# A change to a kernel

A Trainium2 kernel in raw Bass. Each change is traced through the code before it is run; then its result is given, and at the end why.

## The inputs

From the reference program:

~~~python
D_MODEL = 1024
BATCH = 1
SEQ = 1024
DEPTH = 1
SSM_WIDTH = D_MODEL // 2
SSM_GROUP = 16
SSM_GROUPS = SSM_WIDTH // SSM_GROUP
SSM_STATE = 64
N_HEADS = 8
HEAD_DIM = 64
ATTN_WIDTH = N_HEADS * HEAD_DIM
KV_DIM = HEAD_DIM
IDX_HEADS = 4
IDX_DIM = 64
INDEX_TOPK = 256
Q_BLOCK = 128
N_BRANCH = 2
D_FF = -(-8 * D_MODEL // (3 * 256)) * 256
RMS_EPS = 1e-6
DT_MIN = 1e-3
DT_MAX = 1e-1
IN_SIZES = (SSM_WIDTH, ATTN_WIDTH, KV_DIM, KV_DIM, IDX_HEADS * IDX_DIM, IDX_DIM, IDX_HEADS, N_BRANCH * D_MODEL)
IN_COLS = sum(IN_SIZES)
IN_SPLITS = tuple(int(s) for s in np.cumsum(IN_SIZES)[:-1])
DEPTH_2 = 2
SSD_HEAD_DIM = 64
SSD_WIDTH = D_MODEL
SSD_HEADS = SSD_WIDTH // SSD_HEAD_DIM
SSD_GROUPS = 4
SSD_STATE = 128
SSD_CONV = 4
SSD_CHUNK = 128
SSD_CONV_CH = SSD_WIDTH + 2 * SSD_GROUPS * SSD_STATE
DA_QK_DIM = 64
DA_V_DIM = 128
DA_HEADS = D_MODEL // DA_V_DIM
DA_QK_WIDTH = DA_HEADS * 2 * DA_QK_DIM
DA_WIDTH = DA_HEADS * DA_V_DIM
REL_BUCKETS = 32
REL_MAX_DIST = 128
def setup_inputs(seed=0):
    out = dict(first_inputs(seed))
    for name, value in second_inputs(seed + 1).items():
        if name != "x":
            out[name + "_2"] = value
    return out
def setup_inputs(seed=0):
    import zlib
    import numpy as np
    out = dict(_drawn_inputs(seed))
    spreads = {}
    factors = {'norm1_g': 3.127,
     'A_re': 8.0,
     'B_re': 3.105,
     'B_im': 3.172,
     'C_re': 3.15,
     'C_im': 3.205,
     'b_glu': 8.0,
     'q_norm_g': 8.0,
     'k_norm_g': 8.0,
     'idx_k_norm_g': 6.019}
    for name, (base, spread) in spreads.items():
        noise = np.random.default_rng([zlib.crc32(name.encode()), seed]).standard_normal(out[name].shape)
        drawn = base * np.exp(spread * noise) if base else spread * noise
        out[name] = __import__('jax').numpy.asarray(drawn.astype(out[name].dtype))
    for name, factor in factors.items():
        out[name] = (out[name] * factor).astype(out[name].dtype)
    return out
~~~

## The kernel

This version passes the check below. Parts that the changes do not touch are left out, as marked.

~~~python
from contextlib import ExitStack
import numpy as np
import concourse.bass as bass
from concourse import mybir
from concourse.alu_op_type import AluOpType as ALU
F32 = mybir.dt.float32
F32R = mybir.dt.float32r
U32 = mybir.dt.uint32
ACT = mybir.ActivationFunctionType
AX = mybir.AxisListType
P = 128
L = 1024
D = 1024
TT = L // P
KD = D // P
NC = 512
EPS = 1e-6
DMA = 16
HUGE = 1e30
class Place:
# ... lines 21 to 28 left out
        for place in self.cleared:
# ... lines 30 to 46 left out
    def sb(self, name, shape, dt=F32, side="left"):
        return self.ctx.enter_context(self.nc.sbuf_tensor(f"{self.tag}_{name}", shape, dt, side=side))
    def ps(self, name, shape, dt=F32):
        return self.ctx.enter_context(self.nc.psum_tensor(f"{self.tag}_{name}", shape, dt))
# ... lines 51 to 68 left out
        self.start, self.per = self.base + self.n, per
# ... lines 70 to 92 left out
def make_identity(nc, ident):
    with Place(nc, "id") as pl:
        zero = pl.sem("zeroed")
        made = pl.sem("made")
        with nc.Block(no_gpsimd_drain=True) as block:
            @block.gpsimd
            def _(pool):
                pool.memset(ident[:, :], 0.0).then_inc(zero, 1)
# ... lines 101 to 104 left out
class FirstChunk:
# ... lines 106 to 109 left out
        assert sum(src.shape[1] for src in loads) == cols
    def load(self, eng, sem):
        at = 0
        for src in self.loads:
            n = src.shape[1]
            eng.dma_start(self.raw[:, :, at:at + n], src.rearrange("(k p) n -> p k n", p=P)).then_inc(sem, DMA)
            at += n
class FirstItems:
    def __init__(self, nc, tag, AT, W, n=2, room=None, shared=None):
        self.n, self.AT, self.W = n, AT, W
        self.spare_sa, self.spare_sw = [], []
        self.place = pl = Place(nc, tag).__enter__()
# ... lines 122 to 134 left out
    def load(self, eng):
        for i in range(self.n):
            eng.dma_start(self.a[:, i, :], self.AT[i * P:(i + 1) * P, 0:NC]).then_inc(self.loaded[i], DMA)
            eng.dma_start(self.w[:, i, :], self.W[i * P:(i + 1) * P, :]).then_inc(self.loaded[i], DMA)
# ... lines 139 to 151 left out
class FirstTiles:
    def __init__(self, AT, W, place, raw_a, raw_w, flat):
        self.n, self.AT, self.W = len(raw_a), AT, W
        self.place, self.flat = place, flat
# ... lines 156 to 159 left out
        self.loaded = [place.sem(f"item_loaded{i}") for i in range(n)]
        self.rounded = place.sem("item_rounded")
        self.split = place.sem("item_split")
    def load(self, eng):
        for i in range(self.n):
            eng.dma_start(self.a[i], self.AT[i * P:(i + 1) * P, 0:NC]).then_inc(self.loaded[i], DMA)
            eng.dma_start(self.w[i], self.W[i * P:(i + 1) * P, 0:NC]).then_inc(self.loaded[i], DMA)
# ... lines 167 to 185 left out
KH = KD // 2
# ... lines 187 to 190 left out
    order = [(name, c) for c in range(2) for name in ("P1", "P2")]
# ... lines 192 to 195 left out
class SevenProducts:
# ... lines 197 to 210 left out
        self.second = begun.w[:, :, :].rearrange("p a n -> p (a n)").rearrange("p (k n) -> p k n", k=KD)
        self.third = self.y[:, 0:2, :].rearrange("p a n -> p (a n)").rearrange("p (k n) -> p k n", k=KD)
        self.w_ld = [pl.sem(f"chunk_loaded{s}") for s in range(2)]
        self.loads, self.order = loads, product_order(chunks)
    def feature(self, p, k):
        return self.y[:, p * HT:(p + 1) * HT, k * P:(k + 1) * P]
    def weights(self, c):
        return self.raw if c % 2 == 0 else self.second if c == 1 else self.third
# ... lines 219 to 229 left out
    def load(self, eng, sem):
        for u, src in enumerate(self.loads):
            eng.dma_start(self.raw[:, :, u * P:(u + 1) * P], src.rearrange("(k p) n -> p k n", p=P)).then_inc(sem, DMA)
# ... lines 233 to 243 left out
def input_norm(nc, tag, x, g, XT, ident, pre, ss):
    with Place(nc, tag) as pl:
# ... lines 246 to 264 left out
        with nc.Block(no_gpsimd_drain=True) as block:
# ... lines 266 to 275 left out
            def _(act):
# ... lines 277 to 294 left out
                act.wait_ge(pre_ld, len(pre.loads) * DMA)
# ... lines 296 to 348 left out
class StateSpace:
# ... lines 350 to 367 left out
    def load(self, eng):
        n = 3 * S_J
        eng.dma_start(self.small[:, 0:3, :], self.src[:, 0:n].rearrange("p (a j) -> p a j", a=3)).then_inc(self.loaded, DMA)
        eng.dma_start(self.BC[:, :, :, :], self.src[:, n:].rearrange("p (a j c) -> p a j c", a=4, c=S_CH)).then_inc(self.loaded, DMA)
# ... lines 372 to 387 left out
def first_projection(nc, tag, XT, segments, pre, ss, kept):
    G, B = 8, 4
    chunks = []
# ... lines 391 to 399 left out
    with Place(nc, tag) as pl:
# ... lines 401 to 407 left out
        out_st = [pl.sem(f"out_stored{b}") for b in range(B)]
# ... lines 409 to 419 left out
        with nc.Block(no_gpsimd_drain=True) as block:
            @block.sync
            def _(sp):
                def load(c):
                    seg, col, width = chunks[c]
                    if c >= 2:
                        sp.wait_ge(split, c - 1)
                    sp.dma_start(raw[:, :, :width], seg[0].rearrange("(k p) n -> p k n", p=P)[:, :, col:col + width]).then_inc(w_ld, DMA)
# ... lines 428 to 559 left out
            def _(pe):
                for i in range(N):
# ... lines 562 to 567 left out
                    split_product(pe, acc[:, i % B, :width], lambda p, k: XT[:, p, k, g * P:(g + 1) * P],
# ... lines 569 to 584 left out
                pl.clear_left(pool)
                link = Link(pool, pool_chain)
                pool.wait_ge(powers, 1)
                for s in range(S_T):
                    ss.cmul(pool, link, (Wn[:, 0, :, s, :], Wn[:, 1, :, s, :]), (cB[:, 0, :, :], cB[:, 1, :, :]),
                            [wide_of(q) for q in pw(S_T - 1 - s)], shape, at0=ss.half)
# ... lines 591 to 597 stand in the diff
    N = NP * KP
    NS, R = 4, 8
    final = XT is None
    F0 = begun.n
    items = [(name, k) for name in REDUCED for k in range(KP)]
# ... lines 603 to 613 stand in the diff
    loads = [0] * N
    for j in range(F0, N):
        loads[j] = 1 + (items[j][0] in ("P1", "P2", "P4")) + 2 * len(early_at.get(j, [])) + (j in late_at) + (j in part_at)
    with Place(nc, tag) as pl:
        y = pl.sb("y", [P, TT, D])
        sq = pl.sb("sq", [P, D]) if room is None else room
# ... lines 620 to 625 left out
        if spare is None:
            spare = pl.sb("sa3", [P, 2, NC], F32R), pl.sb("sw3", [P, 2, NC], F32R)
        sa, sw = begun.sa + [spare[0]], begun.sw + [spare[1]]
        long, short = list(long), list(short)
        extra = 3 * KP - 2 * F0 + 2 * R - len(long) - len(short)
        if extra > 0:
            long += tiles_of(pl.sb("tiles", [P, extra * NC]))
        RA2, RA3 = ([(short or long).pop(0) for _ in range(KP)] for _ in range(2))
        RA = list(begun.a) + [long.pop(0) for _ in range(F0, KP)]
        ring_w = list(begun.w) + [long.pop(0) for _ in range(F0, R)]
        ring_a = [long.pop(0) for _ in range(R)]
# ... lines 637 to 654 left out
        out_st = pl.store_sem("out_stored")
# ... lines 656 to 665 left out
        def rows(k, second):
            return slice((second * KP + k) * P, (second * KP + k + 1) * P)
        def tokens(k, second, late):
            return AT[rows(k, second), late * NC:(late + 1) * NC]
        def weights(name, k):
            if name in ("P1", "P2"):
                return W[rows(k, name == "P2"), 0:NC]
            if name == "P3":
                return W[rows(k, 1), NC:D]
            q = MADE.index(name)
            return TW[k * P:(k + 1) * P, q * NC:(q + 1) * NC]
        def operands(i):
            name, k = items[i]
            s = (i - F0) % R
            return {"P1": RA[k], "P2": ring_a[s], "P6": RA[k], "P5": RA2[k], "P7": RA3[k], "P3": RA[k],
                    "P4": ring_a[s]}[name], ring_w[s]
        def wait_loaded(eng, j):
            eng.wait_ge(item_ld[(j - F0) % R], sum(loads[j % R if j % R >= F0 else j % R + R:j + 1:R]) * DMA)
        def wait_split(eng, name, k):
            if place[name, k] < F0:
                eng.wait_ge(begun.split, place[name, k] + 1)
            else:
                eng.wait_ge(split, place[name, k] + 1 - F0)
        def wait_used(eng, i):
            if i % KP == KP - 1:
                eng.wait_ge(summed, HT * (i // KP + 1))
            else:
                eng.wait_ge(used, i + 1 - i // KP)
        def added_to(name, t):
            return HT * REDUCED.index(name) + t + 1
        with nc.Block(no_gpsimd_drain=True) as block:
            @block.sync
            def _(sp):
# ... lines 699 to 725 stand in the diff
                    if j == place["P7", KP // 2]:
                        if final:
                            sp.dma_start(gb[:, :], g.partition_broadcast(P)).then_inc(g_ld, DMA)
                        else:
                            sp.dma_start(gc[:, :], g.rearrange("(k p) -> p k", p=P),
                                         allow_slow_non_contiguous=True).then_inc(g_ld, DMA)
                    if not final and j == place["P4", 6]:
                        sp.wait_ge(s4, KP)
                        pre.load(sp, pre_ld)
            @block.tensor
            def _(pe):
                for i, (name, k) in enumerate(items):
# ... lines 738 to 742 left out
                    for t in range(HT):
                        if k == 0 and REDUCED.index(name) >= 2:
                            pe.wait_ge(added, added_to(REDUCED[REDUCED.index(name) - 2], t))
                        mm = split_product(pe, acc[:, b, t, :], lambda q, _: sa[s][:, q, t * P:(t + 1) * P],
                                           lambda q, _: sw[s][:, q, :], range(1),
                                           start=k == 0 and name in ("P1", "P2", "P5"), stop=k == KP - 1, skip=True)
                        if k == KP - 1:
                            mm.then_inc(summed, 1)
                    if k < KP - 1:
# ... lines 752 to 765 left out
            def _(act):
                def square(n, t, cols, row, wait):
# ... lines 768 to 770 left out
                    act.activation(sq[:, 0:cols.stop - cols.start], y[:, t, cols], ACT.Square,
                                   accum_out=st[:, row, t:t + 1]).then_inc(squared, 1)
# ... lines 773 to 779 left out
                for i, (name, k) in enumerate(items):
# ... lines 781 to 791 left out
                    if not final and name == "P4" and k >= KP - PARTS:
                        q = k - (KP - PARTS)
                        if q == 0:
                            act.wait_ge(pre_ld, len(pre.loads) * DMA)
                        at = slice(q * KQ, (q + 1) * KQ)
                        act.activation(pre.ws[:, 0, at, :], pre.raw[:, at, :], ACT.Copy).then_inc(pre_hi, 1)
# ... lines 798 to 815 left out
            def _(dve):
                def add(name, t):
                    b, late, right = INTO[name]
                    part = y[:, late * HT + t, right * NC:(right + 1) * NC]
                    if t == 0 and name in ("P1", "P6", "P5", "P4"):
                        wait_loaded(dve, part_of[late, right])
                    dve.wait_ge(summed, HT * REDUCED.index(name) + t + 1)
                    if name in ("P2", "P7", "P3"):
                        dve.wait_ge(added, added_to({"P2": "P1", "P7": "P5", "P3": "P6"}[name], t))
                    dve.tensor_tensor(part, acc[:, b, t, :], part, ALU.add).then_inc(added, 1)
                def token_sums(k):
                    wait_loaded(dve, early_of[k])
                    wait_split(dve, "P1", k)
                    dve.tensor_tensor(RA2[k], RA3[k], RA2[k], ALU.add).then_inc(s1, 1)
                    dve.tensor_tensor(RA3[k], RA3[k], RA[k], ALU.subtract)
                    dve.wait_ge(s1, k + 1)
                    dve.tensor_tensor(RA[k], RA2[k], RA[k], ALU.subtract).then_inc(s2, 1)
                def last_token_sum(k):
                    wait_loaded(dve, late_of[k])
                    wait_split(dve, "P6", k)
                    dve.tensor_tensor(RA[k], RA2[k], RA[k], ALU.subtract).then_inc(s4, 1)
# ... lines 837 to 919 left out
def reduce_tokens_seven(nc, tag, AT, W, res, out, g, begun, turns, X7, W_next):
# ... lines 921 to 924 left out
    F0 = begun.n
    with Place(nc, tag) as pl:
# ... lines 927 to 946 left out
        out_st = [pl.store_sem(f"out_stored{q}") for q in range(2)]
# ... lines 948 to 953 left out
        late = pl.sem("second_half_moved")
# ... lines 955 to 965 left out
        def tokens(a):
            return a.rearrange("p (t n) -> p t n", t=HT)
# ... lines 968 to 972 left out
        with nc.Block(no_gpsimd_drain=True) as block:
            @block.sync
            def _(sp):
                if F0:
                    sp.wait_ge(begun.split, F0)
                for i in range(F0, N):
# ... lines 979 to 982 left out
                    sp.dma_start(a[:, s, :], AT[k * P:(k + 1) * P, p * NC:(p + 1) * NC]).then_inc(ld[s], DMA)
                    sp.dma_start(w[:, s, :], W[k * P:(k + 1) * P, :]).then_inc(ld[s], DMA)
# ... lines 985 to 988 left out
                for u, v in enumerate(W_next):
                    sp.dma_start(X7.second[:, :, u * P:(u + 1) * P], v.rearrange("(k p) n -> p k n", p=P)).then_inc(X7.w_ld[1], DMA)
# ... lines 991 to 1022 left out
            def _(act):
# ... lines 1024 to 1036 left out
                def move_late(i):
                    k = LATE[i]
                    act.wait_ge(turned, KD + i + 1)
                    act.activation(feature(1, k), tokens(pT[:, k, :]), ACT.Copy, scale=gc[:, k:k + 1]).then_inc(late, 1)
                    if k >= KH:
                        act.activation(X7.moving("B22", 0, k - KH), pT[:, k, :], ACT.Copy, scale=gc[:, k:k + 1]).then_inc(b22, 1)
                for i in range(N):
# ... lines 1044 to 1054 left out
                    if p and 2 <= k < 2 + len(PRE):
                        name, src, slot = PRE[k - 2]
                        if k == 2:
                            act.wait_ge(pre_ld, len(X7.loads) * DMA)
                        if name in SUMS:
                            act.wait_ge(pre_sum, {"P6": 2, "P5": 3, "P7": 1}[name])
# ... lines 1061 to 1074 left out
            def _(dve):
# ... lines 1076 to 1123 left out
                for j in range(KH):
                    r11, r12, r22 = feature(0, j), feature(1, j), feature(1, j + KH)
                    dve.wait_ge(late, 2 * j + 2)
# ... lines 1127 to 1130 left out
                    dve.scalar_tensor_tensor(X7.moving("B22", 1, j), pT[:, j + KH, :], gc[:, j + KH:j + KH + 1],
                                             X7.moving("B22", 0, j).bitcast(F32), ALU.mult, ALU.subtract).then_inc(b22_lo, 1)
            @block.gpsimd
            def _(pool):
# ... lines 1135 to 1138 left out
                for i in range(N):
# ... lines 1140 to 1144 left out
                    if i == F0:
                        pool.dma_start(y[:, :, :], res.rearrange("(t p) n -> p t n", p=P)).then_inc(res_ld, DMA)
# ... lines 1147 to 1150 left out
                    if p and 2 <= k < 6:
                        if k == 2:
                            pool.wait_ge(pre_ld, len(X7.loads) * DMA)
                        else:
                            pool.wait_ge(pre_sum, k - 2)
                        X7.add(pool, X7.raw, k - 2).then_inc(pre_sum, 1)
# ... lines 1157 to 1159 left out
def swiglu_up(nc, tag, X7, Wg, Wu, hT, begun, outputs):
    chunks = Wg.shape[1] // P
    order = X7.order
    at = {key: i for i, key in enumerate(order)}
    R = X7.RING
# ... lines 1165 to 1168 left out
    with Place(nc, tag) as pl:
# ... lines 1170 to 1172 left out
        blocks = [(W, TW, k) for W, TW in outputs for k in range(W.shape[0] // P // 2)]
        room = [X7.y[:, 3 + 2 * s:5 + 2 * s, :].rearrange("p a n -> p (a n)").rearrange("p (a n) -> p a n", a=4) for s in range(2)]
# ... lines 1175 to 1180 left out
        b_st = [pl.store_sem(f"block_sums_stored{s}") for s in range(2)]
# ... lines 1182 to 1198 left out
        out_st = [pl.store_sem(f"out_stored{s}") for s in range(2)]
# ... lines 1200 to 1202 left out
        def tokens(a):
            return a.rearrange("p (t n) -> p t n", t=HT)
# ... lines 1205 to 1213 left out
        with nc.Block(no_gpsimd_drain=True) as block:
            @block.sync
            def _(sp):
                def load_blocks(b):
                    W, _, k = blocks[b]
                    KP = W.shape[0] // P // 2
                    if b >= 2:
                        sp.wait_ge(b_st[b % 2], b // 2 * DMA)
                    for q in range(2):
                        sp.dma_start(room[b % 2][:, 2 * q:2 * q + 2, :].rearrange("p a n -> p (a n)"),
                                     W[(q * KP + k) * P:(q * KP + k + 1) * P, :]).then_inc(b_ld[b % 2], DMA)
                def store_sums(b):
                    _, TW, k = blocks[b]
                    sp.wait_ge(b_made, 4 * (b + 1))
                    sp.dma_start(TW[k * P:(k + 1) * P, :], room[b % 2][:, :, :].rearrange("p a n -> p (a n)")).then_inc(b_st[b % 2], DMA)
                for c in range(2, chunks):
                    sp.wait_ge(split, turn[at["P3", c - 2]])
                    for u, v in enumerate((Wgv, Wuv)):
                        sp.dma_start(X7.weights(c)[:, :, u * P:(u + 1) * P], v[:, :, c * P:(c + 1) * P]).then_inc(w_ld[c % 2], DMA)
# ... lines 1233 to 1277 left out
            def _(act):
                def round_operand(i):
# ... lines 1280 to 1283 left out
                    if c and name in SUMS:
                        act.wait_ge(added, 4 * c + {"P6": 2, "P5": 3, "P7": 1, "P3": 4}[name] - 4)
# ... lines 1286 to 1288 left out
                def round_difference(name, j):
                    if name in made:
                        act.wait_ge(made[name], j + 1)
                    act.activation(tokens(X7.moving(name, 0, j)), difference(name, j), ACT.Copy).then_inc(made_hi[name], 1)
# ... lines 1293 to 1297 left out
                def keep_first(c):
                    act.wait_ge(summed, at["P1", c] + 1)
# ... lines 1300 to 1338 left out
            def _(dve):
# ... lines 1340 to 1348 left out
                def next_sums(c, some):
# ... lines 1350 to 1352 left out
                    for q in some:
                        if q:
                            dve.wait_ge(added, 4 * c - 4 + q)
                        X7.add(dve, X7.weights(c), q).then_inc(added, 1)
# ... lines 1357 to 1366 left out
                dve.wait_ge(summed, at["P2", 0] + 1)
# ... lines 1368 to 1385 left out
                for i, (name, c) in enumerate(order):
# ... lines 1387 to 1415 left out
                    turn_of = ("P6", "P5", "P7", "P4", "P3").index(name) if name in ("P6", "P5", "P7", "P4", "P3") else None
# ... lines 1417 to 1419 left out
                    if (name, c) == ("P7", chunks - 1):
                        begun.subtract(dve)
            @block.gpsimd
            def _(pool):
                for j in range(KH):
                    split_difference(pool, "T3", j)
                pl.clear_left(pool)
                for c in range(chunks):
                    pool.wait_ge(h0, c + 1)
                    pool.dma_start(hT[c * P:(c + 1) * P, 0:NC], gate0[:, :]).then_inc(out_st[0], DMA)
                    pool.wait_ge(gate1_out, c + 1)
# ... lines 1431 to 1437 stand in the diff
    with Place(nc, tag) as pl:
        raw = first_raw.rearrange("p (t k) n -> p t k n", t=2)
        w = pl.sb("w", [P, 2, 2, KS, D], F32R)
        y = pl.sb("y", [P, 2, 2, KS, L], F32R)
        g = pl.sb("g", [P, 2, 2, NC])
        part = pl.sb("part", [P, 2, 2, NC])
# ... lines 1444 to 1453 left out
        out_st = [pl.sem(f"out_stored{s}") for s in range(2)]
# ... lines 1455 to 1530 left out
A_H, A_D = 8, 64
# ... lines 1532 to 1538 left out
def sparse_prepare(nc, tag, p1, gains, F, V, wi, ident, ss, kept):
    R = WI0 + I_H - Q0
    NH = A_H + 2
    B = 4
    with Place(nc, tag) as pl:
        row = pl.sb("row", [P, 2, R])
# ... lines 1545 to 1561 left out
        stored = pl.sem("features_stored")
# ... lines 1563 to 1565 left out
        out_st = [pl.sem(f"scan_stored{b}") for b in range(B)]
        with nc.Block(no_gpsimd_drain=True) as block:
            @block.sync
            def _(sp):
                def rows(t):
                    if t >= 2:
                        sp.wait_ge(scaled, t - 1)
                    sp.dma_start(row[:, t % 2, :], p1[t * P:(t + 1) * P, Q0:Q0 + R]).then_inc(ld[t % 2], DMA)
# ... lines 1574 to 1642 left out
            def _(dve):
                link = Link(dve, chain)
                for t in range(TT):
# ... lines 1646 to 1655 left out
                    for q0, n, c, o in ((0, A_H, 0, 0), (A_H, 1, K0 - Q0, 4), (A_H, 1, K0 - Q0, 4.5),
                                        (A_H + 1, 1, KI0 - Q0, 7), (A_H + 1, 1, KI0 - Q0, 7.5)):
                        dst = xs[:, s, :, :].rearrange("p a b -> p (a b)")[:, int(o * P):int(o * P) + n * A_D]
# ... lines 1659 to 1665 left out
                    dve.tensor_tensor(F[:, :, t * P:(t + 1) * P], pT[:, s, :, :],
                                      gc[:, :].unsqueeze(2).to_broadcast([P, 8, P]), ALU.mult).then_inc(stored, 1)
            @block.tensor
            def _(pe):
# ... lines 1670 to 1683 left out
                for t in range(TT):
                    pe.wait_ge(scaled, t + 1)
                    if t >= 2:
                        pe.wait_ge(stored, t - 1)
# ... lines 1688 to 1701 left out
def masks_and_gates(nc, tag, F, wi, M, XT, Wg, gT, constants):
    FIRST = TOPK // P
    CW, G, B = 2 * P, 4, 4
    chunks = Wg.shape[1] // CW
    blocks = list(range(FIRST, TT))
# ... lines 1707 to 1716 left out
    with Place(nc, tag) as pl:
# ... lines 1718 to 1729 left out
        value, probe, enough, level = (word[:, i, :] for i in range(4))
# ... lines 1731 to 1738 left out
        counted = pl.sem("signs_summed")
# ... lines 1740 to 1750 left out
        out_st = [pl.sem(f"out_stored{b}") for b in range(B)]
# ... lines 1752 to 1759 left out
        with nc.Block(no_gpsimd_drain=True) as block:
            @block.sync
            def _(sp):
                def load(c):
                    sp.dma_start(w[:, c % 2, :, :], Wv[:, :, c * CW:(c + 1) * CW]).then_inc(w_ld[c % 2], DMA)
# ... lines 1765 to 1779 left out
            def _(pe):
# ... lines 1781 to 1791 left out
                for c in range(chunks):
                    s = c % 2
                    pe.wait_ge(split, c + 1)
                    for g in range(G):
# ... lines 1796 to 1798 left out
                        split_product(pe, g_acc[:, i % B, :], lambda p, k: ws[:, s, p, k, m * P:(m + 1) * P],
                                      lambda p, k: XT[:, p, k, h * NC:(h + 1) * NC], range(KD)).then_inc(summed, 1)
# ... lines 1801 to 1841 left out
            def _(dve):
# ... lines 1843 to 1856 left out
                for i in range(ROUNDS):
                    if i == 0:
                        dve.tensor_copy(probe, value).then_inc(probed, 1)
                    else:
                        dve.tensor_tensor(probe, value, bits[:, i - 1:i].to_broadcast([P, NB]), ALU.bitwise_xor).then_inc(probed, 1)
# ... lines 1862 to 1883 left out
                for b in ON_ACT:
                    far, up = rel[:, 0, 0:width[b]], rel[:, 1, 0:width[b]]
# ... lines 1886 to 1937 left out
def attend_and_scan(nc, tag, F, V, M, ident, yT, p1, prm, kept, ysT, W_ssm, ahead):
# ... lines 1939 to 1943 left out
    place = {}
# ... lines 1945 to 1954 left out
        S = pl.sb("S", [P, 3, L])
# ... lines 1956 to 1995 left out
        out_st = [pl.store_sem(f"out_stored{q}") for q in range(2)]
# ... lines 1997 to 2405 left out
H2, P2, G2, N2 = 16, 64, 4, 128
X2 = H2 * P2
# ... lines 2408 to 2410 left out
D_H, D_QK, D_V = 8, 64, 128
# ... lines 2412 to 2420 left out
def even_inputs(nc, tag, XT, pre, rest, Wx, Wqk, qkT, Wdt, cw, cb, ident, bcT, xbt, rel_bias, one_hot, skew, far, lam, lam_src, mixer):
    G, B = 8, 4
    chunks = [(W, dst, func, i * NC) for W, dst, func in rest for i in range(W.shape[1] // NC)]
# ... lines 2424 to 2428 left out
    order = [("P1", 0), ("P2", 0)]
# ... lines 2430 to 2433 left out
    R = 5
    FEATURES = X2 // P
    with Place(nc, tag) as pl:
# ... lines 2437 to 2465 left out
        blocks = {"B11": XT[:, :, 0:KH, 0:NC], "B21": XT[:, :, KH:KD, 0:NC], "B12": XT[:, :, 0:KH, NC:L], "B22": XT[:, :, KH:KD, NC:L],
# ... lines 2467 to 2479 left out
        out_st = [pl.store_sem(f"out_stored{b}") for b in range(B)]
# ... lines 2481 to 2493 left out
        row = pl.sem("row_summed")
# ... lines 2495 to 2504 left out
        whole = pl.sem("features_put_together")
# ... lines 2506 to 2523 left out
        PARTS_AT = {"C11": 0, "C22": 1, "C21": 2, "C12": 3}
# ... lines 2525 to 2542 left out
        with nc.Block(no_gpsimd_drain=True) as block:
# ... lines 2544 to 2906 left out
            def _(pool):
# ... lines 2908 to 2932 left out
                def store_parts(c, which):
                    W, col = pairs_of[c]
                    b, n, up, late = PARTS_AT[which], part_no(c, which), which[1] == "2", which[2] == "2"
# ... lines 2936 to 2942 left out
                for i in range(NA):
                    W, dst, func, col = chunks[i // G]
# ... lines 2945 to 2976 left out
class MixerStart:
# ... lines 2978 to 2981 left out
        self.place = pl = Place(nc, tag).__enter__()
# ... lines 2983 to 2998 left out
    def load(self, sp):
        for k, src in self.parameters:
            sp.dma_start(self.hd[:, k, :], src.partition_broadcast(P)).then_inc(self.loaded, DMA)
# ... lines 3002 to 3058 left out
        self.place = pl = Place(nc, tag).__enter__()
# ... lines 3060 to 3089 left out
def ssd_mixer(nc, tag, mixer, attention, xbt, bcT, z, norm_w, ident, yT):
# ... lines 3091 to 3093 left out
    with Place(nc, tag) as pl:
# ... lines 3095 to 3142 left out
        out_st = [pl.sem(f"out_stored{s}") for s in range(2)]
# ... lines 3144 to 3148 left out
        with nc.Block(no_gpsimd_drain=True) as block:
# ... lines 3150 to 3194 left out
            def _(pool):
# ... lines 3196 to 3203 left out
                pool.tensor_copy(unit[:, :], ident[:, :]).then_inc(rounded, 1)
# ... lines 3205 to 3207 left out
                for c in range(NCH):
# ... lines 3209 to 3213 left out
                    pool.tensor_tensor(heads(XD[:, :]), heads(X[c % NS][:, 0:X2]), bc64(hd[:, 3, :]), ALU.mult).then_inc(xk, 1)
# ... lines 3215 to 3337 left out
            def _(dve):
# ... lines 3339 to 3354 left out
                def mean(c):
                    dve.wait_ge(sq, c + 1)
                    dve.tensor_scalar(sm[:, c % 2, 1:2], sm[:, c % 2, 0:1], 1.0 / X2, EPS, ALU.mult, ALU.add).then_inc(mn, 1)
# ... lines 3358 to 3403 left out
def diff_attend(nc, tag, start, far, lam, subln, ident, flip, yT, begun):
    N = 2 * TT
    with Place(nc, tag) as pl:
# ... lines 3407 to 3410 left out
        S = pl.sb("S", [P, 2, 2, L])
        E = pl.sb("E", [P, 2, 2, L])
        W = pl.sb("W", [P, 2, L])
# ... lines 3414 to 3449 left out
        out_st = pl.store_sem("out_stored")
# ... lines 3451 to 3455 left out
        with nc.Block(no_gpsimd_drain=True) as block:
# ... lines 3457 to 3488 left out
            def _(pe):
# ... lines 3490 to 3553 left out
                pe.wait_ge(kept, D_H * TT + 2)
# ... lines 3555 to 3632 left out
            def _(act):
# ... lines 3634 to 3671 left out
                def body(h, s, r, first, last):
                    if first:
                        act.wait_ge(near_ld, D_H * DMA)
# ... lines 3675 to 3690 left out
                        if k == BIAS_STEP and not last:
                            set_bias(h + 1, 1 - s)
                        if k == 4 and last:
                            begun.round(act)
                heads(act, body)
                keep(D_H - 1, 1, TT - 1)
# ... lines 3697 to 3703 stand in the diff
HALVES = [P >> (i + 1) for i in range(LEVELS)]
SUBS = LEVELS + 2
HP = P // 2
def level_masks():
    s = np.arange(P)[:, None]
    parts = []
    for h in HALVES:
        b, t = np.divmod(np.arange(HP), h)
        for later in (1, 0):
            q = b * 2 * h + later * h + t
            parts.append((s // (2 * h) == q[None, :] // (2 * h)) & (s % (2 * h) // h == 1 - later))
    parts.append(s == np.arange(P)[None, :])
    return np.concatenate(parts, axis=1).astype(np.uint16)
def odd_recurrence(nc, tag, XT, W, lower, masks, norm_w, ident, yT, pre, begun, KE):
    C = TT
    CW = 2 * P
    CHUNKS = 2 * R_H
    MW = 2 * LEVELS * HP + P
    Wv = W.rearrange("(k p) n -> p k n", p=P)
    def qf_chunk(h):
        return 0 if h == 0 else 2 * h - 1
    def ig_chunk(h):
        return 2 * h + 2 if h < R_H - 1 else CHUNKS - 1
    def head_of(o):
        if o == 0:
            return 0, 0
        if o == CHUNKS - 1:
            return 1, R_H - 1
        return (0, (o + 1) // 2) if o % 2 else (1, (o - 2) // 2)
    def fill_of(n, j):
        if j < 4:
            return 4 * qf_chunk(n + 1) + j if n + 1 < R_H else None
# ... lines 3736 to 3738 left out
    turns = {}
# ... lines 3740 to 3747 left out
    with Place(nc, tag) as pl:
# ... lines 3749 to 3754 left out
        Q = pl.sb("Q", [P, 2, L])
        F = pl.sb("F", [P, 3, L])
        V = pl.sb("V", [P, 2, C, R_D])
        G = pl.sb("G", [P, 2, C, R_D])
# ... lines 3759 to 3762 left out
        AT = pl.sb("AT", [P, 2, C, P])
# ... lines 3764 to 3809 left out
        out_st = pl.store_sem("out_stored")
# ... lines 3811 to 3820 left out
        def items(step, begin=None):
# ... lines 3822 to 3826 left out
        with nc.Block(no_gpsimd_drain=True) as block:
            @block.sync
            def _(sp):
                def load(o):
                    what, h = head_of(o)
                    if o >= 2:
                        sp.wait_ge(split, o - 1)
                    for i in range(2):
                        col = (2 * what + i) * R_W + h * R_D
                        sp.dma_start(raw[:, :, i * P:(i + 1) * P], Wv[:, :, col:col + P]).then_inc(w_ld, DMA)
# ... lines 3837 to 3843 left out
                def step(n, j):
# ... lines 3845 to 3848 left out
                    if Cs and j == 6:
                        sp.wait_ge(tm, turns["O", n - 2, 1] + 1)
# ... lines 3851 to 3855 left out
                        if n == R_H:
                            sp.wait_ge(summed, 4 * CHUNKS)
                            sp.wait_ge(tr, turns["K", R_H - 1, 1] + 1)
# ... lines 3859 to 3861 left out
            def _(pe):
# ... lines 3863 to 3886 left out
                def step(n, j):
# ... lines 3888 to 3912 left out
                    if B:
                        i = m * C + j
                        if j == 0:
                            pe.wait_ge(moved, 4 * ig_chunk(m) + 4)
                            pe.wait_ge(at, m * SUBS + SUBS)
                            pe.wait_ge(tm, turns["K", m, 1] + 1)
# ... lines 3919 to 3937 left out
            def _(dve):
# ... lines 3939 to 3969 left out
                def step(n, j):
# ... lines 3971 to 4009 left out
                    if B:
# ... lines 4011 to 4018 left out
                        if j == 0 and m >= 2:
                            dve.wait_ge(tr, turns["O", m - 2, 1] + 1)
# ... lines 4021 to 4027 left out
            def _(act):
# ... lines 4029 to 4031 left out
                def evict(g):
# ... lines 4033 to 4035 left out
                    if what == 0:
# ... lines 4037 to 4042 left out
                        dst = Q[:, h % 2, half * NC:(half + 1) * NC] if q < 2 else F[:, h % 3, half * NC:(half + 1) * NC]
                        act.activation(dst, acc[:, g % 2, :], ACT.Copy).then_inc(moved, 1)
# ... lines 4045 to 4051 left out
                def move(key, dst):
                    k = turns[key]
                    act.wait_ge(tr, k + 1)
                    if key[0] == "O":
                        act.activation(dst[:, 0::2, :], pK[:, 0::2, :], ACT.Copy, scale=nw[:, :])
                        act.activation(dst[:, 1::2, ::-1], pK[:, 1::2, :], ACT.Copy, scale=nw[:, :]).then_inc(tm, 1)
                    else:
                        act.activation(dst, pK[:, :, :], ACT.Copy).then_inc(tm, 1)
# ... lines 4060 to 4116 left out
            def _(pool):
# ... lines 4118 to 4127 left out
                def begin():
                    pool.memset(AT[:], 0.0).then_inc(zeroed, 1)
# ... lines 4130 to 4141 left out
                def step(n, j):
# ... lines 4143 to 4146 left out
                    if A and j == 0:
                        if n:
                            pool.wait_ge(tr, turns["K", n - 1, 1] + 1)
# ... lines 4150 to 4158 left out
                    g = fill_of(n, j)
                    if g is not None and g // 4 + 1 < CHUNKS:
                        if g % 4 == 1:
                            rounded_part(g // 4 + 1)
                        if g % 4 == 2:
                            rest_part(g // 4 + 1)
                    if Pn and j == C - 1:
# ... lines 4166 to 4172 stand in the diff
GATE_AT = V_AT + D
def build_program(nc, a, out):
    def scratch(name, *shape):
        return nc.dram_tensor(name, shape, F32, kind="Internal").ap()
    p1 = scratch("first_projection", L, WI0 + I_H)
    kept = {"E": scratch("scan_decays", P, S_E), "m8": scratch("scan_radius", P, S_J), "CP": scratch("scan_out", P, S_CP),
            "WT": scratch("scan_in", P, 2 * S_J * P), "K": scratch("scan_kernels", S_CH, S_GROUPS, P)}
    gT = scratch("gates", 2 * D, L)
    ysT, yaT, mT = scratch("y_ssm", S_W, L), scratch("y_att", A_H * A_D, L), scratch("merged", D, L)
    x1, hT, x2 = scratch("x1", L, D), scratch("hidden", a["w_ffn_gate"].shape[2], L), scratch("x2", L, D)
    z = scratch("z", L, X2)
    xbt, bcT = scratch("x_b", L, 2 * X2), scratch("b_c", 2 * G2 * N2, L)
    qkT = tuple(nc.dram_tensor(n, (2 * D, L), F32R, kind="Internal").ap() for n in ("q_k_hi", "q_k_lo"))
    vg, skew = scratch("v_g", L, 2 * D), scratch("skew", P * D_H * SKEW)
    yT, x3 = scratch("y_even", 2 * D, L), scratch("x3", L, D)
    yhT = scratch("y_odd", R_W, L)
    TW = [scratch(f"weight_sums_{n}", a[n].shape[1] // 2, 4 * NC) for n in ("w_ffn_down", "even_w_out_2", "odd_w_out_2")]
    Place.left = []
    with ExitStack() as ctx:
        ident = ctx.enter_context(nc.sbuf_tensor("ident", [P, P], F32))
        make_identity(nc, ident)
        s5 = {n: a[n][0] for n in ("D_skip", "w_glu", "b_glu")}
        w = a["w_in"][0]
        with ExitStack() as first:
            XT = first.enter_context(nc.sbuf_tensor("l0_XT", [P, 2, KD, L], F32R, side="right"))
            late = Place(nc, "l0s").__enter__()
            with Place(nc, "l0w") as pw:
                pre = FirstChunk(pw, NC, [w[:, 0:NC]])
                ss = StateSpace(pw, late, a["s_parameters"])
                input_norm(nc, "l0_norm", a["x"][0], a["norm1_g"][0], XT, ident, pre, ss)
                first_projection(nc, "in", XT, ((w[:, 0:2 * NC], p1[:, 0:2 * NC], False, ACT.Copy),
                                                (w[:, 2 * NC:WI0 + I_H], p1[:, 2 * NC:WI0 + I_H], False, ACT.Copy)), pre,
                                 ss, kept)
            merge_place = Place(nc, "merge_first").__enter__()
            F = merge_place.sb("F", [P, 8, L])
            with Place(nc, "att") as pa:
# ... lines 4209 to 4211 left out
                sparse_prepare(nc, "ap", p1, (a["q_norm_g"][0], a["k_norm_g"][0], a["idx_k_norm_g"][0]), F, V, wi, ident, ss, kept)
                late.close()
                masks_and_gates(nc, "am", F, wi, M, XT, w[:, WI0 + I_H:], gT,
# ... lines 4215 to 4217 left out
                attend_and_scan(nc, "aa", F, V, M, ident, yaT, p1, s5, kept, ysT, a["w_proj_ssm"][0], ahead)
        begun = FirstItems(nc, "out1_first", mT, a["w_out"][0], 1)
# ... lines 4220 to 4222 left out
        raw_w = tiles_of(begun.w[:, :, :].rearrange("p a n -> p (a n)"))
        following = FirstTiles(hT, a["w_ffn_down"][0], down_place, tiles_of(begun.a[:, :, :].rearrange("p a n -> p (a n)")) + raw_w[3:],
                               raw_w[:3], down_place.sb("split", [P, 6 * D], F32R, side="right"))
        with Place(nc, "ffn") as pl:
            chunks = a["w_ffn_gate"].shape[2] // P
            X7 = SevenProducts(pl, begun, following, [a[n][0][:, 0:P] for n in ("w_ffn_gate", "w_ffn_up")], chunks)
# ... lines 4229 to 4235 stand in the diff
        far = dif.sb("far", [P, D_H])
        lam = dif.sb("lam", [P, 1])
        flip = dif.sb("flip", [P, P])
        early = Place(nc, "ssd_early").__enter__()
        first_loads = early.sb("first", [P, 2 * G2 * P + XB2])
        with Place(nc, "l1_room") as pl:
            room = tiles_of(pl.sb("tiles", [P, 56 * NC]))
        with Place(nc, "l1") as pl:
            XT = pl.sb("XT", [P, 2, KD, L], F32R)
# ... lines 4245 to 4251 stand in the diff
                               first_loads, xbt, bcT)
            even_inputs(nc, "even", XT, pre, (
                (e[:, Z_AT:XBC_AT], z, ACT.Silu),
                (e[:, GATE_AT:GATE_AT + D], vg[:, D:2 * D], ACT.Silu),
                (e[:, V_AT:GATE_AT], vg[:, 0:D], ACT.Copy)),
                e[:, XBC_AT:DT_AT], e[:, QK_AT:V_AT], qkT, e[:, DT_AT:QK_AT],
                a["conv_w_2"][0], a["conv_b_2"][0], ident, bcT, xbt, a["rel_bias_2"], a["one_hot"], skew,
# ... lines 4259 to 4261 left out
        begun = FirstTiles(yT, a["even_w_out_2"][0], out2_place, raw[:3], raw[3:], out2_place.sb("split", [P, 6 * D], F32R, side="right"))
        attention = AttentionStart(nc, "da_first", qkT, vg, skew)
        ssd_mixer(nc, "ssd", mixer, attention, xbt, bcT, z, a["ssd_norm_w_2"][0], ident, yT[0:X2, :])
        early.close()
        stored = diff_attend(nc, "da", attention, far, lam, a["subln_w_2"][0], ident, flip, yT[X2:X2 + D, :], begun)
        attention.close()
        o = a["odd_w_in_2"][0]
        with Place(nc, "l2_room") as pl:
            room = tiles_of(pl.sb("tiles", [P, 44 * NC]))
        with Place(nc, "l2") as pl:
            XT = pl.sb("XT", [P, 2, KD, L], F32R)
            pre = FirstChunk(pl, 2 * P, [o[:, 0:P], o[:, R_W:R_W + P]])
            reduce_blocks(nc, "out2", yT, a["even_w_out_2"][0], TW[1], x2, x3, a["norm_w_2"][1], begun, None,
                          room[:32], room[32:], (ident, flip), XT, pre, stored)
# ... lines 4276 to 4278 left out
            raw_w = tiles_of(pre.raw[:, :, :].rearrange("p k n -> p (k n)"))
            flat = XT[:, :, :, :].rearrange("p a k l -> p (a k l)")
            begun = FirstTiles(yhT, a["odd_w_out_2"][0], Place(nc, "out3_first").__enter__(), tiles_of(KE) + raw_w[3:], raw_w[:3],
                               flat[:, 0:6 * D])
            stored = odd_recurrence(nc, "hg", XT, o, a["hgrn_lower_bounds_2"], a["level_masks"], a["hgrn_norm_w_2"][0], ident,
# ... lines 4284 to 4312 left out
~~~

## The check

Each version is built for the chip and then run in the instruction-level simulator with its race detector on. The run must end, and the outputs must be finite and agree with the reference within bounds. A version can fail by a data race, a semaphore race, a deadlock, NaN or inf, wrong values, a read of memory that it has not written, or a refusal by the build. The simulator fills memory that was never written with NaN and refuses most reads of bytes that still belong to an earlier tile.

## Change 1, to the kernel above

~~~diff
--- before.py
+++ after.py
@@ -591,7 +591,7 @@
 MADE = ("P5", "P7", "P4", "P6")
 REDUCED = ("P1", "P2", "P6", "P5", "P7", "P3", "P4")
 INTO = {"P1": (0, 0, 0), "P2": (1, 0, 0), "P6": (0, 0, 1), "P5": (1, 1, 1), "P7": (0, 1, 1), "P3": (1, 0, 1), "P4": (0, 1, 0)}
-def reduce_blocks(nc, tag, AT, W, TW, res, out, g, begun, spare, long, short, turns=None, XT=None, pre=None, after=(), room=None):
+def reduce_blocks(nc, tag, AT, W, TW, res, out, g, begun, spare, long, short, turns=None, XT=None, pre=None, after=(), sums_stored=(), room=None):
     K = W.shape[0]
     KP = K // P // 2
     NP = len(REDUCED)
@@ -603,11 +603,11 @@
     place = {item: i for i, item in enumerate(items)}
     early_at, sums_at, late_at, last_at = {}, {}, {}, {}
     for k in range(KP):
-        early_at.setdefault(F0 + 2 + (3 * k) // 2, []).append(k)
-        sums_at.setdefault(F0 + 4 + (3 * k) // 2, []).append(k)
+        early_at.setdefault(F0 + 4 + (3 * k) // 2, []).append(k)
+        sums_at.setdefault(F0 + 6 + (3 * k) // 2, []).append(k)
         late_at[place["P5", k] + R] = k
         last_at[place["P3", k] - 3] = k
-    part_at = {place["P1", KP // 2]: (0, 0), place["P6", 0]: (0, 1), place["P5", 0]: (1, 1), place["P7", 0]: (1, 0)}
+    part_at = {place["P2", 0]: (0, 0), place["P6", 0]: (0, 1), place["P5", 0]: (1, 1), place["P7", 0]: (1, 0)}
     early_of = {k: j for j, some in early_at.items() for k in some}
     late_of = {k: j for j, k in late_at.items()}
     part_of = {part: j for j, part in part_at.items()}
@@ -699,27 +699,32 @@
                 sp.wait_ge(begun.split, F0)
                 def load(j, dst, src):
                     sp.dma_start(dst, src).then_inc(item_ld[(j - F0) % R], DMA)
-                for j in range(F0, F0 + R):
-                    load(j, ring_w[j - F0], weights(*items[j]))
-                for stored, value in after:
-                    sp.wait_ge(stored, value)
+                waits = list(after)
+                def load_tokens(j, dst, k, second, late):
+                    while waits and waits[0][0] <= second * KP + k:
+                        sp.wait_ge(*waits.pop(0)[1:])
+                    load(j, dst, tokens(k, second, late))
                 whole = res.rearrange("(t p) n -> p t n", p=P)
                 for j in range(F0, N):
                     name, k = items[j]
                     if j >= F0 + R:
                         wait_split(sp, *items[j - R])
-                        load(j, ring_w[(j - F0) % R], weights(name, k))
+                    if j == place["P6", 0]:
+                        assert not waits
+                        for stored, value in sums_stored:
+                            sp.wait_ge(stored, value)
                     if name == "P1":
-                        load(j, RA[k], tokens(k, 0, 0))
+                        load_tokens(j, RA[k], k, 0, 0)
+                    load(j, ring_w[(j - F0) % R], weights(name, k))
                     if name == "P2":
-                        load(j, ring_a[(j - F0) % R], tokens(k, 1, 0))
+                        load_tokens(j, ring_a[(j - F0) % R], k, 1, 0)
                     if name == "P4":
-                        load(j, ring_a[(j - F0) % R], tokens(k, 1, 1))
+                        load_tokens(j, ring_a[(j - F0) % R], k, 1, 1)
                     for q in early_at.get(j, []):
-                        load(j, RA3[q], tokens(q, 0, 1))
-                        load(j, RA2[q], tokens(q, 1, 1))
+                        load_tokens(j, RA3[q], q, 0, 1)
+                        load_tokens(j, RA2[q], q, 1, 1)
                     if j in late_at:
-                        load(j, RA2[late_at[j]], tokens(late_at[j], 1, 0))
+                        load_tokens(j, RA2[late_at[j]], late_at[j], 1, 0)
                     if j in part_at:
                         t, n = part_at[j]
                         load(j, y[:, t * HT:(t + 1) * HT, n * NC:(n + 1) * NC], whole[:, t * HT:(t + 1) * HT, n * NC:(n + 1) * NC])
@@ -1431,7 +1436,8 @@
                     pool.tensor_tensor(up1[:, :], up1[:, :], gate1[:, :], ALU.mult).then_inc(h1, 1)
                     pool.wait_ge(h1, c + 1)
                     pool.dma_start(hT[c * P:(c + 1) * P, NC:2 * NC], up1[:, :]).then_inc(out_st[1], DMA)
-    return [(out_st[s], chunks * DMA) for s in range(2)] + [(b_st[s], len(range(s, len(blocks), 2)) * DMA) for s in range(2)]
+    hidden_stored = [(row, out_st[s], n * DMA) for row, n in ((0, chunks - 1), (chunks - 1, chunks)) for s in range(2)]
+    return hidden_stored, [(b_st[s], len(range(s, len(blocks), 2)) * DMA) for s in range(2)]
 def merge_branches(nc, tag, ysT, yaT, Ws, Wa, gT, mT, begun, first_raw, ahead):
     KS = 4
     G = 2 * KD
@@ -3697,7 +3703,7 @@
                 root(D_H - 1, 1)
                 for i in range(PIECES):
                     move_head(D_H - 1, i, i % 2)
-    return [(out_st, D_H * DMA)]
+    return [(X2 // P, out_st, (D_H - 1) * DMA), (X2 // P + D_H - 1, out_st, D_H * DMA)]
 R_H, R_D = 16, 128
 R_W = R_H * R_D
 LEVELS = 7
@@ -4166,7 +4172,7 @@
                         pool.wait_ge(bs, n + 2)
                         exponents(n + 1, 0)
                 items(step, begin)
-    return [(out_st, R_H * DMA)]
+    return [(0, out_st, (R_H - 1) * DMA), (R_H - 1, out_st, R_H * DMA)]
 Z_AT, XBC_AT, DT_AT = 0, X2, X2 + XB2 + G2 * N2
 QK_AT = DT_AT + H2
 V_AT = QK_AT + 2 * D
@@ -4229,7 +4235,7 @@
             reduce_tokens_seven(nc, "out1", mT, a["w_out"][0], a["x"][0], x1, a["norm2_g"][0], begun, (ident, ident), X7,
                                 [a[n][0][:, P:2 * P] for n in ("w_ffn_gate", "w_ffn_up")])
             out1_first, begun = begun, following
-            stored = swiglu_up(nc, "up", X7, a["w_ffn_gate"][0], a["w_ffn_up"][0], hT, begun,
+            stored, sums_stored = swiglu_up(nc, "up", X7, a["w_ffn_gate"][0], a["w_ffn_up"][0], hT, begun,
                                list(zip((a["w_ffn_down"][0], a["even_w_out_2"][0], a["odd_w_out_2"][0]), TW)))
         e = a["even_w_in_2"][0]
         dif = ctx.enter_context(Place(nc, "dif"))
@@ -4245,7 +4251,7 @@
             pre = FirstChunk(pl, NC, [e[:, Z_AT:Z_AT + NC]])
             spare = out1_first.sw[0][:, :, :].rearrange("p a n -> p (a n)")[:, 0:D].rearrange("p (a n) -> p a n", a=2)
             reduce_blocks(nc, "down", hT, a["w_ffn_down"][0], TW[0], x1, x2, a["norm_w_2"][0], begun, (out1_first.sa[0], spare),
-                          room[:32], room[32:], (ident, ident), XT, pre, stored, first_loads[:, 0:D])
+                          room[:32], room[32:], (ident, ident), XT, pre, stored, sums_stored, first_loads[:, 0:D])
             begun.close()
             out1_first.close()
             mixer = MixerStart(nc, "ssd_first", a["dt_bias_2"][0], a["A_log_2"][0], a["D_skip_2"][0],
~~~

### Trace

1. The diff, in order.
- `reduce_blocks` gains `sums_stored=()` before `room`.
- `early_at` and `sums_at` move two items later. `part_at` for (0, 0) moves from `place["P1", KP // 2]` to `place["P2", 0]`. These touch `RA2`, `RA3`, `y` and the `item_ld` counts.
- The sync queue no longer loads R weight tiles ahead of all the `after` waits. `load_tokens` takes waits off a list by row number, and `sums_stored` is waited at `place["P6", 0]`.
- `swiglu_up` returns two lists; `diff_attend` and `odd_recurrence` return (row, semaphore, value) triples.
- The `down` call passes `sums_stored` before the room.

2. Shapes. D_FF is 11 * 256 = 2816, so `chunks` is 22 and KP is 11 for `down`. For `out2` and `out3` K is 2048, so KP is 8. `FirstTiles` receives three weight tiles (`raw_w[:3]`, `raw[3:]`); n is `len(raw_a)`, and `raw[:3]` for `out2` gives F0 = 3. With R = 8 the first ring reuse is at j = 11.

3. Do the row numbers match what is read? `tokens(k, second, late)` reads rows block `second * KP + k`, and the test compares that same number. In `down`, block c is written by `hT[c * P:(c + 1) * P, ...]`, one store per half. The first wait, row 0 at 21 * 16 = 336 on both semaphores, stands before blocks 0 to 20; row 21 waits for 352. In `out2` the heads lie in blocks 8 to 15: row 8 waits 7 * 16 = 112 and row 15 waits 128. In `out3`, row 0 waits 240 and row 15 waits 256. Every list is sorted by row, so the `while` never skips an entry that guards a lower row.

4. Can 336 be reached by part of store 20 and part of store 21? The Trainium skill's DMA page warns that two DMAs in flight on one semaphore can fill a count together. The printed stores are `pool.dma_start(hT[...], gate0[:, :])` and the `up1` one, each from one buffer with its own semaphore. Store 21 follows `h0` (or `h1`) at 22, so its source has been rewritten after store 20 read it. That rewrite needs the completion of store 20, whose only completion signal is `out_st`; the rewrite's wait itself is in an omitted line. With it, store 21 cannot add to the count before 336.

5. The same question for `diff_attend` and `odd_recurrence`. Each has one `out_st` for all heads, with one store per head by the totals `D_H * DMA` and `R_H * DMA`. The store lines and the output buffers are left out. The 16 outputs of `odd_recurrence`, 4 KiB per partition each, would suggest reused buffers, and reuse guarded by one semaphore would already need ordered stores; the print does not confirm it. This remains the open risk.

6. Are the first eight blocks of yT in `out2` covered without a wait? They come from `ssd_mixer`, whose `out_st` are ordinary `pl.sem` semaphores. The earlier `stored` list named only the `diff_attend` semaphore as well, so this ordering was never taken from `after`; nothing is removed for those blocks.

7. Does the assertion hold at j = `place["P6", 0]`? In `down` j = 22, and item 21 is P2 with k = 10, whose row is 21; that drains the last entries. In the other two, item 15 reads row 15. The list is empty in all three, including the default `()`.

8. Are the made weights read before they are stored? `weights` uses TW for P5, P7, P4 and P6 only. P6 is the first of them in `REDUCED`, and the `sums_stored` waits come before `load(j, ring_w...)` in that iteration. Previously they sat inside `stored`. `out2` and `out3` read TW[1] and TW[2], but `down` has waited for all of `b_st` before them. Closed.

9. Load counts. For a P1 item: one weight and one token load, `loads[j]` = 2. P2 and P4 give 2, each early k adds 2, late adds 1 and part adds 1. `(3 * k) // 2` gives distinct values 0, 1, 3, 4, ..., so each early item adds exactly 2. All loads of j still go to `item_ld[(j - F0) % R]`, and those of j + 8 follow `wait_split` on item j. `load_tokens` issues exactly one `load`, so sums agree.

10. Are the later sums in time? In `down`, k = 0 loads at item 7 and sums at 9; k = 5 loads at 14 and sums at 16; k = 10 loads at 22 and sums at 24. P6 needs `RA[k]` at 22 + k, so 32 for the last. With KP = 8: k = 7 loads at 17, sums at 19, needed at 23; k = 0 sums at 9, needed at 16. Two items lie between each load and its sum, as before. Later loads into RA2 and RA3 still precede the late reload at `place["P5", k] + R`, in `down` item 41 for k = 0. No overwrite arises.

11. Could the moved residual part hang the vector queue? `add("P1", 0)` waits on item KP's loads. In `down` j = 11 needs, beyond the `begun.split` wait, only the split of item 3; in the others j = 8 needs no split beyond that wait. That load follows token waits on stores from the preceding stage, which need nothing from this one. PE needs `added` for P1 only at P6, item 2 * KP. No cycle forms.

12. Arguments. The `down` call lists `stored, sums_stored, first_loads[:, 0:D]`, which lands on `after`, `sums_stored`, `room`. `out2` ends at `stored`. The `out3` call is left out, as is the point where the left semaphores are cleared; the waits now end later, at most at the last P2 item, and a clear would have to follow them. Nothing printed in `reduce_blocks` clears them.

13. Weighing. No buffer, engine operand or DRAM range is misaligned by the change. The riskiest new accesses are the token reads while the last block's store is in flight; the disjoint block numbers and the test `waits[0][0] <= second * KP + k` close the data side, and the single-buffer stores support the count in `swiglu_up`. A semaphore race in the two stages whose stores are unseen is the remaining danger. The forecast is a pass.

Verdict before the run: it passes the check (chance of passing: 77 in 100).

### Result

The version failed with a data race.

~~~text
RaceCondition: Single-core race (core 0)
WRITE(down_y) without proper synchronization with prior op READ(ffn_y) that updates up_out_stored1 to 352, but this WRITE only waited on up_out_stored1 >= 336 since its last clear or decrement (64 increments before that are not counted). Both are SDMA packets (numbered per (queue, engine) ring, over the whole run, in the order their producers registered them): prior is packets on SWDGE queue 0 (qPoolDynamic) engines 0,1,2,3,4,5,6,7,8,9,10,11,12,13,14,15 (#62 on engine 0); current is packets on HWDGE queue of SP (qSPDynamicHW) engines 0,1,2,3,4,5,6,7,8,9,10,11,12,13,14,15 (#402 on engine 0): di [cut]
Prior Instruction I-12626 :  PL DMACopy wait:S[up_second_half_gated]>=22 out=[dt.float32@hidden_set+2753024:[[1024, 128], [1, 512]]] in=[dt.float32@ffn_y_set+2048:[[8192, 128], [1, 512]]] queue=qPoolDynamic mode=Copy oob_is_err=True cce_op=AluOpType.bypass single_packet=False ant_dge_precooked=False  update:S[up_out_stored1]+=16
Current Instruction I-12679 :  SP DMACopy out=[dt.float32@down_y_set:[[8192, 128], [1024, 4], [1, 512]]] in=[dt.float32@x1_set:[[1024, 128], [131072, 4], [1, 512]]] queue=qSPDynamicHW mode=Copy oob_is_err=True cce_op=AluOpType.bypass single_packet=False ant_dge_precooked=True  update:S[down_item_loaded0]+=16
~~~

## Trying a fix

The prior instruction is the last store of `up`: from `ffn_y`, waiting for `up_second_half_gated` 22 and raising `up_out_stored1` to 352. The current one loads the residual part (0, 0) into `down_y`, which reuses those bytes; the message is cut afterwards. In `down` that part stands at `place["P2", 0]`, j = 11. By then `load_tokens` has waited only for row 0, hence 336; row 21, hence 352, comes at j = 21. The new row-wise `waits` guard DRAM rows, not the stores' SBUF sources. Moving `sums_stored` to P6 (j = 22) leaves the same slip: `room` of `swiglu_up` also lies in `X7.y`, so an overlap is likely. A repair must finish both lists before the first write of `y`. The common `P2` point also mends `out2` and `out3`.

~~~diff
--- before.py
+++ after.py
@@ -710,6 +710,7 @@
                     if j >= F0 + R:
                         wait_split(sp, *items[j - R])
-                    if j == place["P6", 0]:
-                        assert not waits
+                    if j == place["P2", 0]:
+                        while waits:
+                            sp.wait_ge(*waits.pop(0)[1:])
                         for stored, value in sums_stored:
                             sp.wait_ge(stored, value)
~~~

All remaining stores are awaited on the sync queue before its first load into `y`, and TW is still guarded before P6. The P1 loads and the first early sums keep their shorter waits. Those stores need nothing from `reduce_blocks`, so no cycle arises, and no load count changes. The open risk is `out2` and `out3`: their P1 loads into `room` still precede the last waits and may overlap store sources whose lines are left out. Chance of passing: 66 in 100.

The patched version passed the check.

The run confirms the cure in the simulator; the patched version was not run on a chip. The patch gives up the overlap of the last store with items 11 to 20 in `down`. "A repair must finish both lists" goes beyond what the message shows: `store_sums` and the `y` load share the SP queue, where each ring puts a later write after an earlier read, though nothing is ordered across engines. Moving the `sums_stored` waits to P2 rests on a guessed overlap and may be needless order; neither it nor mending `out2` and `out3` was tested alone.

## Why change 1 failed

The deciding rule is that a wait for a store guards the store's SBUF source as well as the DRAM rows it writes. Before the change, `for stored, value in after:` finished every listed store ahead of all loads into `y`.

A chip could be harmed: by the Trainium skill's DMA page only a completion semaphore orders DMAs on different queues, so x1 data could overwrite the second half of hidden block 21 before its store has read it. How often this would happen was not measured.

The trace in hindsight. Step 13 went wrong: "the disjoint block numbers and the test `waits[0][0] <= second * KP + k` close the data side". It also named the token reads as the riskiest new accesses, where the residual load into `y` was. Step 3 checked the stores only as writers of DRAM rows. Step 4 looked at their source buffers only for rewrites within `swiglu_up`, and never asked whether a later load reuses those bytes. Step 11 took up the moved residual load, but asked only whether it could hang.

The printed code invited the question. `with Place(nc, "ffn") as pl:` ends before `y = pl.sb("y", [P, TT, D])` is allocated, and the outgoing waits were the only printed guard on the last store's source. Item 11 is stated in step 11 and item 21 with row 21 in step 7; the two were not put side by side. The exact addresses are not printed; the possible reuse is.

Step 12's "at most at the last P2 item" is one item short for `sums_stored`, which change 1 waits for at `place["P6", 0]`; the reported race does not turn on it. Step 5's worry, a count filled by two stores in the later stages, is not what was reported; the patched version passes in the simulator. Under change 1 `out2` and `out3` had the same early `y` load (item 8 before row 15); whether bytes overlap there was not shown.

To carry over. When a full wait on stores is split by the DRAM rows to be read, also list the SBUF sources of those stores, and check that each later write into those bytes follows a wait that covers the store reading them, or is ordered after that read in another way.
